# A change to a kernel

A Trainium2 kernel in raw Bass. Each change is traced through the code before it is run; then its result is given, and at the end why.

## The inputs

From the reference program:

~~~python
D_MODEL = 1024
BATCH = 1
SEQ = 256
DEPTH = 2
GRID_W = 64
CTX_LEN = 256
WIN_H = 8
WIN_W = 16
HD_A = 64
H_A = D_MODEL // 2 // HD_A
H_B = 4
DV_B = D_MODEL // 2 // H_B
DK_B = DV_B // 2
MLSTM_CHUNK = 64
HD_C = 128
H_C = D_MODEL // HD_C
KV_C = max(H_C // 4, 1)
Q_BLOCK = 128
ROPE_THETA = 10000.0
N_EXPERTS = 16
N_GROUPS = 4
EXP_PER_GROUP = N_EXPERTS // N_GROUPS
TOP_K = 2
D_FF_EXPERT = D_MODEL // 2
N_EVEN = (DEPTH + 1) // 2
N_ODD = DEPTH // 2
D_MIX = H_A * HD_A + H_B * DV_B
SIZES_EVEN = (H_A * HD_A, H_A * HD_A, H_A * HD_A,
              H_B * DK_B, H_B * DK_B, H_B * DV_B, H_B * DV_B, 4 * H_B)
D_IN_EVEN = sum(SIZES_EVEN)
SIZES_ODD = (H_C * HD_C, KV_C * HD_C, KV_C * HD_C)
D_IN_ODD = sum(SIZES_ODD)
EPS = 1e-6
NEG_BIG = -1e30
N_HEADS = 8
HEAD_DIM = 128
N_KV_HEADS = 2
ROPE_FRACTION_DIV = 4
ROPE_THETA_2 = 500000.0
IDX_HEADS = 8
IDX_DIM = 64
TOPK_MAX = 256
CONF_WIDTH = D_MODEL
CONF_KERNEL = 31
SC_WIDTH = D_MODEL
SC_KERNEL = 3
FFN_DIM = 2816
def setup_inputs(seed=0):
    out = dict(first_inputs(seed))
    for name, value in second_inputs(seed + 1).items():
        if name != "x":
            out[name + "_2"] = value
    return out
def setup_inputs(seed=0):
    import zlib
    import numpy as np
    out = dict(_drawn_inputs(seed))
    spreads = {}
    factors = {'na_q_norm_g': 8.0,
     'na_k_norm_g': 7.615,
     'na_rpb': 8.0,
     'gqa_q_norm_g': 5.25,
     'gqa_k_norm_g': 5.199,
     'q_norm_g_2': 5.98,
     'k_norm_g_2': 5.862,
     'conf_conv_b_2': 4.98,
     'conf_ln_b_2': 8.0,
     'ffn_conv_b_2': 4.958}
    for name, (base, spread) in spreads.items():
        noise = np.random.default_rng([zlib.crc32(name.encode()), seed]).standard_normal(out[name].shape)
        drawn = base * np.exp(spread * noise) if base else spread * noise
        out[name] = __import__('jax').numpy.asarray(drawn.astype(out[name].dtype))
    for name, factor in factors.items():
        out[name] = (out[name] * factor).astype(out[name].dtype)
    return out
~~~

## The kernel

This version passes the check below. Parts that the changes do not touch are left out, as marked.

~~~python
from contextlib import ExitStack
import numpy as np
import concourse.bass as bass
from concourse import mybir
F32 = mybir.dt.float32
BF16 = mybir.dt.bfloat16
ALU = mybir.AluOpType
ACT = mybir.ActivationFunctionType
AX = mybir.AxisListType.X
P = 128
D = 1024
KT = D // P
RING = 3
COLS = 512
EPS = 1e-6
BIG = 1e30
S_LAT = 256
S_CTX = 256
LT = S_LAT // P
CT = S_CTX // P
GRID_W = 64
ROWS = S_LAT // GRID_W
H_A, HD_A = 8, 64
H_B, DK_B, DV_B = 4, 64, 128
D_IN_EVEN = 3 * H_A * HD_A + 2 * H_B * DK_B + 2 * H_B * DV_B + 4 * H_B
AQ, AK, AV = 0, 512, 1024
MQ, MK, MV, MO, MG = 1536, 1792, 2048, 2560, 3072
MQ0, MK0, MV0, MO0, MG0 = 0, MK - MQ, MV - MQ, MO - MQ, MG - MQ
H_C, KV_C, HD_C = 8, 2, 128
N_EXP, N_GROUPS, EPG = 16, 4, 4
# ... lines 31 to 33 left out
CONF_K, SC_K = 31, 3
# ... lines 35 to 40 left out
class Signal:
# ... lines 42 to 48 stand in the diff
        serial[0] += 1
        return stack.enter_context(nc.sbuf_tensor(name, shape, dt))
    def signal(name):
        return Signal(ctx.enter_context(nc.semaphore(name)))
    bank = [ctx.enter_context(nc.psum_tensor(f"bank{i}", [P, COLS], F32)) for i in range(8)]
    ring = [sb(ctx, f"ring{i}", [P, KT * COLS]) for i in range(RING)]
    x = sb(ctx, "x", [P, 4, D])
    hT = sb(ctx, "hT", [P, KT, 512])
    ident = sb(ctx, "ident", [P, P])
    ones = sb(ctx, "ones", [P, P])
    eps_col = sb(ctx, "eps_col", [P, 1])
    stats = sb(ctx, "stats", [P, 3, 64])
# ... lines 61 to 67 stand in the diff
    bank_free_dve = signal("bank_free_dve")
    act_out = signal("act_out")
    dve_out = signal("dve_out")
# ... lines 71 to 74 left out
    probsT_ready = signal("probsT_ready")
    pv_ready = signal("pv_ready")
    head_stored = signal("head_stored")
    chunks = [0]
    block = ctx.enter_context(nc.Block())
    class Stage:
        def __init__(self):
            self.before = stage_done.n
            self.members = 0
# ... lines 84 to 87 left out
            def _(eng):
                if before:
                    eng.wait_ge(stage_done.sem, before)
                fn(eng)
                eng.drain()
                eng.sem_inc(stage_done.sem, 1)
        def tensor(self, fn):
            self._run(block.tensor, fn)
        def vector(self, fn):
            self._run(block.vector, fn)
        def scalar(self, fn):
            self._run(block.scalar, fn)
        def gpsimd(self, fn):
            self._run(block.gpsimd, fn)
        def end(self):
            stage_done.n += self.members
    def chunk(n):
        return ring[n % RING]
    def stream(parts):
        n0 = chunks[0]
        @block.sync
        def _(sp):
            for j, pieces in enumerate(parts):
# ... lines 111 to 114 left out
                for off, src in pieces:
# ... lines 116 to 120 left out
                    sp.dma_start(dst, src).then_inc(chunk_landed[n % RING].sem, 16)
# ... lines 122 to 126 left out
    used_at = {}
    def arrived(eng, n):
# ... lines 129 to 148 stand in the diff
        pool.drain()
# ... lines 150 to 176 stand in the diff
        @st.tensor
        def _(pe):
            for k in range(n_feat):
                if k >= 8:
                    pe.wait_ge(bank_free_act.sem, a0 + k - 7)
                for i in range(n_tok):
                    mm = pe.transpose(bank[k % 8][:, i * P:(i + 1) * P], src(i, k), ident[:, :])
                mm.then_inc(bank_full.sem, 1)
# ... lines 185 to 198 left out
    def linear(lhs, tiles, parts, evac, on="vector", side=None, accumulate=None, lead=None):
        g = accumulate or 1
        nt = len(tiles)
        f0, n0 = bank_full.n, chunks[0]
# ... lines 203 to 208 left out
        stream([pieces for _, _, pieces in parts])
        st = Stage()
# ... lines 211 to 250 left out
        on_vector, on_scalar = head_norm_programs(views, d, tmp)
        st = Stage()
# ... lines 253 to 255 left out
    def head_norm_programs(views, d, tmp):
        n = [v.shape[1] for v in views]
        at = [sum(n[:j]) for j in range(len(n))]
        total = sum(n)
        a0, d0 = act_out.n, dve_out.n
# ... lines 261 to 273 left out
        def on_scalar(act):
            act.wait_ge(dve_out.sem, d0 + 1)
            act.activation(stats[:, 1, 0:total], stats[:, 0, 0:total], ACT.Sqrt,
                           scale=1.0 / d, bias=eps_col[:, :]).then_inc(act_out.sem, 1)
# ... lines 278 to 292 stand in the diff
                    for lt, rhs, lo, start, stop in units[s][0]:
                        mm = pe.matmul(S[s % 2][:, lo:lo + rhs.shape[1]], lt, rhs,
# ... lines 295 to 305 left out
                if s >= 2:
# ... lines 307 to 311 left out
                    for j, v in enumerate(vs):
                        mm = pe.matmul(O[u % 2][:, 0:v.shape[1]], probsT[:, u % 2, j * P:(j + 1) * P],
                                       v, start=(j == 0), stop=(j == len(vs) - 1))
# ... lines 315 to 328 stand in the diff
                    if u >= 2:
                        dve.wait_ge(pv_ready.sem, v0 + u - 1)
                    dve.tensor_copy(probsT[:, u % 2, 0:units[u][1]],
                                    T[u % 2][:, 0:units[u][1]]).then_inc(probsT_ready.sem, 1)
# ... lines 333 to 338 stand in the diff
                        act.wait_ge(turned_ready.sem, t0 + s - 1)
                    act.activation(probs[:, s % 2, 0:units[s][1]], S[s % 2][:, 0:units[s][1]], ACT.Exp,
                                   bias=col[:, 0, s % 4:s % 4 + 1],
                                   accum_out=col[:, 2, s % 4:s % 4 + 1]).then_inc(probs_ready.sem, 1)
                if s >= 2:
# ... lines 344 to 347 left out
                    act.activation(dst, O[u % 2][:, 0:dst.shape[1]], ACT.Copy,
                                   scale=col[:, 3, u % 4:u % 4 + 1]).then_inc(head_stored.sem, 1)
        for sig in (scores_ready, max_ready, probs_ready, turned_ready, probsT_ready, pv_ready, head_stored):
            sig.n += n
# ... lines 352 to 418 stand in the diff
            out = []
            if n_ctx:
# ... lines 421 to 431 stand in the diff
            tmp = sb(mem, f"po{serial[0]}", [P, 2, COLS])
            def evac(eng, c, i, b):
                m, cols = tiles[i], slice(c * COLS, (c + 1) * COLS)
                t = tmp[:, i % 2, :]
                eng.drain()
# ... lines 437 to 444 left out
    def moe(l, tiles, gateb):
# ... lines 446 to 450 left out
        def sem(name):
            return ctx.enter_context(nc.semaphore(f"{name}{l}"))
# ... lines 453 to 695 left out
    def route(l, mem, rank, wgt, first, mine, iota, passes, nt, keep_rows):
        f0, a0 = bank_full.n, act_out.n
        sc = sb(mem, f"r_sc{l}", [P, nt, N_EXP])
# ... lines 699 to 705 left out
        before = sb(mem, f"r_before{l}", [P, P])
# ... lines 707 to 710 left out
        st = Stage()
# ... lines 712 to 724 left out
        def _(pe):
            for m in range(nt):
                for k in range(KT):
                    mm = pe.matmul(bank[m][:, 0:N_EXP], hT[:, k, m * P:(m + 1) * P], router_w[:, k, :],
                                   start=(k == 0), stop=(k == KT - 1))
            mm.then_inc(bank_full.sem, 1)
        @st.scalar
        def _(act):
            keep_rows(act)
            act.wait_ge(bank_full.sem, f0 + 1)
            for m in range(nt):
                act.activation(sc[:, m, :], bank[m][:, 0:N_EXP], ACT.Sigmoid)
        bank_full.n += 1
        st.end()
        st = Stage()
# ... lines 740 to 794 left out
        st = Stage()
        f0 = bank_full.n
# ... lines 797 to 806 left out
        def _(dve):
# ... lines 808 to 828 left out
            dve.drain()
# ... lines 830 to 836 stand in the diff
            with ExitStack() as m2:
                proj_a = sb(m2, "proj_a", [P, 4, MQ])
                bias = sb(m2, "na_bias", [P, LT, H_A, S_LAT])
# ... lines 840 to 842 left out
                for qr in range(ROWS):
                    b = qr % 2
                    for h in range(H_A):
                        at = h * n_r * n_c + (7 - qr) * n_c + 15 - 63
# ... lines 847 to 853 stand in the diff
                    widths = [min(COLS, hi - c) for c in starts]
                    def evac(eng, c, i, b, dst=dst, widths=widths):
# ... lines 856 to 878 stand in the diff
            pool.memset(flip[:, :], 0.0)
            pool.drain()
            for b in range(2):
                pool.affine_select(out=flip[:, 64 * b:64 * b + 64], in_=flip[:, 64 * b:64 * b + 64],
                                   compare_op=ALU.not_equal, fill=1.0, base=-(64 * b + 63),
# ... lines 884 to 895 stand in the diff
             lambda k: [(0, 512, gain[:, 0:1], 0.0)])
        turn(lambda i, k: proj[:, i, AK + k * P:AK + (k + 1) * P], lambda k: kT[:, k, :], 4, 4,
             lambda k: [(0, 512, gain[:, 1:2], 0.0)])
        units = []
        for h in range(H_A):
            hp = slice(64 * (h % 2), 64 * (h % 2) + 64)
            for m in range(4):
# ... lines 903 to 905 left out
                if m >= CT:
# ... lines 907 to 920 stand in the diff
# ... lines 921 to 927 left out
# ... lines 928 to 940 stand in the diff
# ... lines 941 to 976 left out
        def _(act):
            act.wait_ge(dve_out.sem, d0 + 1)
            act.activation(t1[:, :, :], t1[:, :, :], ACT.Exp, scale=-1.0)
            act.drain()
            act.activation(t1[:, :, :], t1[:, :, :], ACT.Ln, bias=1.0).then_inc(act_out.sem, 1)
# ... lines 982 to 984 left out
        st = Stage()
        @st.tensor
        def _(pe):
            for q in range(2):
                for t in range(4):
                    dst = bank[q][0:8, t * P:(t + 1) * P]
                    pe.matmul(dst, fw[:, t, q, :], ident[:, :], start=True, stop=False)
                    mm = pe.matmul(dst, bw[:, turned_tile[t], q, :], rev[:, :], start=False, stop=True)
                mm.then_inc(bank_full.sem, 1)
# ... lines 994 to 1009 left out
        st = Stage()
        f0, d0 = bank_full.n, dve_out.n
# ... lines 1012 to 1037 left out
        def _(act):
            act.wait_ge(dve_out.sem, d0 + 2)
            act.activation(colc[:, :, 2, :], colc[:, :, 2, :], ACT.Exp)
# ... lines 1041 to 1043 left out
        st = Stage()
        s0, m0, p0, x0, v0, h0 = (scores_ready.n, max_ready.n, probs_ready.n, probsT_ready.n, pv_ready.n,
                                  head_stored.n)
# ... lines 1047 to 1142 left out
        for sig, k in ((scores_ready, 4 * nr), (max_ready, nr), (probs_ready, 4 * nr), (probsT_ready, 4 * nr),
                       (pv_ready, nr), (head_stored, nr), (dve_out, 4 * nr)):
# ... lines 1145 to 1148 left out
        st = Stage()
        a0 = act_out.n
        @st.scalar
        def _(act):
            for m in range(4):
                act.activation(proj[:, m, MO0:MO0 + 512], proj[:, m, MO0:MO0 + 512], ACT.Sigmoid)\
# ... lines 1155 to 1160 stand in the diff
                dve.wait_ge(act_out.sem, a0 + m + 1)
# ... lines 1162 to 1168 stand in the diff
            kv = sb(mem, "gkv", [P, 4, 512])
            o = sb(mem, "go", [P, LT, D])
            w = rows(A["odd_w_in"][0])
            linear(lambda c, m, k: hT[:, k, m * P:(m + 1) * P], [2, 3],
                   [(KT, COLS, [(0, w[:, :, c * COLS:(c + 1) * COLS])]) for c in range(2)],
                   lambda eng, c, i, b: eng.activation(q[:, i, c * COLS:(c + 1) * COLS], b[:, :], ACT.Copy),
# ... lines 1175 to 1192 stand in the diff
            @st.vector
# ... lines 1194 to 1229 left out
    small = {}
    def load_second_block(mem):
        small["rope"] = sb(mem, "s_rope", [P, LT, 2, 16])
        small["ropei"] = sb(mem, "s_ropei", [P, LT, 2, 8])
        small["causal"] = sb(mem, "s_causal", [P, LT, S_LAT])
        loads = [(small["rope"][:, :, :, :], A["rope_seq"]), (small["ropei"][:, :, :, :], A["rope_idx"]),
                 (small["causal"][:, :, :], A["causal"])]
        for l in range(2):
# ... lines 1238 to 1240 left out
            loads += [(t["gcols"][:, 0, :], A["norm1_cols"][l]), (t["gcols"][:, 1, :], A["norm2_cols"][l]),
                      (t["cw"][:, :, :], A["conf_w"][l]), (t["sw"][:, :, :], A["sc_w"][l]),
                      (t["gain"][:, 0, :], A["q_norm_g_2"][l:l + 1, :].to_broadcast([P, HD_C])),
# ... lines 1244 to 1256 stand in the diff
                with ExitStack() as mem:
                    xn = sb(mem, f"h_xn{l}{v}", [P, LT, D])
# ... lines 1259 to 1283 left out
            normed(1)
# ... lines 1285 to 1291 stand in the diff
                if first:
                    return eng.tensor_tensor(merged[:, i, cols], b[:, :], gv, ALU.mult)
                eng.drain()
                eng.tensor_tensor(tmp[:, i, :], b[:, :], gv, ALU.mult)
                eng.drain()
# ... lines 1297 to 1300 left out
        f0, n0, fa, fd = bank_full.n, chunks[0], bank_free_act.n, bank_free_dve.n
# ... lines 1302 to 1304 left out
        st = Stage()
# ... lines 1306 to 1320 left out
        def _(act):
            for c in range(len(parts)):
                act.wait_ge(bank_full.sem, f0 + c + 1)
                evac_act(act, c, [bank[2 * (c % 4)], bank[2 * (c % 4) + 1]]).then_inc(bank_free_act.sem, 1)
        @st.vector
        def _(dve):
            for c in range(len(parts)):
                dve.wait_ge(bank_full.sem, f0 + c + 1)
                evac_dve(dve, c, [bank[2 * (c % 4)], bank[2 * (c % 4) + 1]], fa).then_inc(bank_free_dve.sem, 1)
        for sig in (bank_full, bank_free_act, bank_free_dve):
            sig.n += len(parts)
        st.end()
    def convolutions(l, mem, w_in, conf, sc, qkv, gates, hcol):
        PAD = 32
        glu = sb(mem, f"c_glu{l}", [P, KT, PAD + S_LAT])
        cx = sb(mem, f"c_cx{l}", [P, KT, 2 + S_LAT])
        tmp = sb(mem, f"c_tmp{l}", [P, 3, 2, COLS])
        cw, sw, vec = small[l]["cw"], small[l]["sw"], small[l]["vec"]
        st = Stage()
        @st.gpsimd
        def _(pool):
            pool.memset(glu[:, :, 0:PAD], 0.0)
            pool.memset(cx[:, :, 0:2], 0.0)
# ... lines 1344 to 1370 left out
        def evac(act, c, i, b):
            if c < 5:
                return act.activation(qkv[:, i, c * COLS:c * COLS + widths[c]], b[:, 0:widths[c]], ACT.Copy)
            return act.activation(gates[:, i, (c - 5) * COLS:(c - 4) * COLS], b[:, :], ACT.Sigmoid)
# ... lines 1375 to 1404 left out
        st = Stage()
        a0, f0, d0 = act_out.n, bank_full.n, dve_out.n
# ... lines 1407 to 1417 left out
        def _(pe):
            for f in range(KT):
                pe.matmul(bank[0][:, 0:S_LAT], ones[:, :], conf[:, f, :], start=(f == 0), stop=(f == KT - 1))
            for f in range(KT):
                pe.wait_ge(act_out.sem, a0 + f + 1)
                mm = pe.matmul(bank[1][:, 0:S_LAT], ones[:, :], sq[:, f, :], start=(f == 0), stop=(f == KT - 1))
            mm.then_inc(bank_full.sem, 1)
# ... lines 1425 to 1445 left out
    def sparse_attention(l, mem, qkv, o, conf_out, sc_out):
        gain, rope, ropei, causal = small[l]["gain"], small["rope"], small["ropei"], small["causal"]
        tmp = sb(mem, f"s_tmp{l}", [P, 2, 1280])
# ... lines 1449 to 1451 left out
        iqT = sb(mem, f"s_iqT{l}", [P, 4, 256])
# ... lines 1453 to 1462 stand in the diff
        def prepare(dve):
# ... lines 1464 to 1496 left out
        st = Stage()
        f0, a0, d0 = bank_full.n, act_out.n, dve_out.n
        jobs = [(i, h) for h in range(IDX_H) for i in range(LT)]
        @st.tensor
        def _(pe):
            for n, (i, h) in enumerate(jobs):
                if n >= 8:
                    pe.wait_ge(act_out.sem, a0 + n - 7)
                hp = slice(64 * (h % 2), 64 * (h % 2) + 64)
                pe.matmul(bank[n % 8][:, 0:S_LAT], iqT[hp, h // 2, i * P:(i + 1) * P], ikT[hp, 0, :],
                          start=True, stop=True).then_inc(bank_full.sem, 1)
        @st.scalar
        def _(act):
            for n, (i, h) in enumerate(jobs):
                act.wait_ge(bank_full.sem, f0 + n + 1)
                if n >= 4:
                    act.wait_ge(dve_out.sem, d0 + n - 3)
                act.activation(rel[:, n % 4, :], bank[n % 8][:, 0:S_LAT], ACT.Relu).then_inc(act_out.sem, 1)
# ... lines 1515 to 1548 left out
        units = []
# ... lines 1550 to 1597 left out
            def evac(eng, c, i, b):
                cols = slice(c * COLS, (c + 1) * COLS)
                return eng.tensor_tensor(x[:, tiles2[i], cols], b[:, :], x[:, tiles2[i], cols], ALU.add)
# ... lines 1601 to 1603 left out
    def feature_products_ffn(parts, evac_act, evac_dve, acc, s0, d0):
        f0, n0, fa, fd = bank_full.n, chunks[0], bank_free_act.n, bank_free_dve.n
# ... lines 1606 to 1608 left out
        st = Stage()
# ... lines 1610 to 1623 left out
        def _(act):
            for c in range(len(parts) + 1):
# ... lines 1626 to 1628 left out
                if c >= 1:
                    act.wait_ge(dve_out.sem, d0 + c)
                    g = acc[:, (c - 1) % 2, 0:2, :]
                    act.activation(g, g, ACT.Silu).then_inc(moe_silu.sem, 1)
        @st.vector
        def _(dve):
            for c in range(len(parts)):
                dve.wait_ge(bank_full.sem, f0 + c + 1)
                evac_dve(dve, c, [bank[2 * (c % 4)], bank[2 * (c % 4) + 1]], fa).then_inc(bank_free_dve.sem, 1)
# ... lines 1638 to 1679 stand in the diff
    qc, kc = np.arange(GRID_W)[:, None], np.arange(GRID_W)[None, :]
# ... lines 1681 to 1697 left out
def layouts(i):
# ... lines 1699 to 1702 left out
    def cols(v):
# ... lines 1704 to 1709 stand in the diff
    a["na_q_gain"] = np.tile(i["na_q_norm_g"][0], 2)[:, None]
    a["na_k_gain"] = np.tile(i["na_k_norm_g"][0], 2)[:, None]
    a["conf_w"], a["sc_w"], a["ffn_w"] = taps(i["conf_conv_w_2"]), taps(i["sc_conv_w_2"]), taps(i["ffn_conv_w_2"])
    a["conf_b"], a["ln_g"], a["ln_b"] = cols(i["conf_conv_b_2"]), cols(i["conf_ln_g_2"]), cols(i["conf_ln_b_2"])
# ... lines 1714 to 1720 stand in the diff
    nc = bacc.Bacc("TRN2", target_bir_lowering=False, num_devices=1)
    arrays, A = {}, {}
    for name, a in layouts({n: np.asarray(v) for n, v in inputs.items()}).items():
        arrays[f"in_{name}"] = a
        A[name] = nc.dram_tensor(f"in_{name}", a.shape, mybir.dt.from_np(a.dtype), kind="ExternalInput").ap()
# ... lines 1726 to 1729 left out
~~~

## The check

Each version is built for the chip and then run in the instruction-level simulator with its race detector on. The run must end, and the outputs must be finite and agree with the reference within bounds. A version can fail by a data race, a semaphore race, a deadlock, NaN or inf, wrong values, a read of memory that it has not written, or a refusal by the build. The simulator fills memory that was never written with NaN and refuses most reads of bytes that still belong to an earlier tile.

## Change 1, to the kernel above

~~~diff
--- before.py
+++ after.py
@@ -42,7 +42,7 @@
     def __init__(self, sem):
         self.sem = sem
         self.n = 0
-def build(nc, A, out, upto=None):
+def build(nc, A, out):
     ctx = ExitStack()
     serial = [0]
     def sb(stack, name, shape, dt=F32):
@@ -61,7 +61,6 @@
     chunk_landed = [signal(f"chunk_landed{i}") for i in range(RING)]
     chunk_used = signal("chunk_used")
     stage_done = signal("stage_done")
-    small_landed = signal("small_landed")
     out_landed = signal("out_landed")
     bank_full = signal("bank_full")
     bank_free_act = signal("bank_free_act")
@@ -129,20 +128,47 @@
         eng.wait_ge(chunk_landed[n % RING].sem, landed_at[n])
     def rows(w):
         return w.rearrange("(t p) n -> p t n", p=P)
-    _small = [0]
-    def load_small(pairs, wait=True):
-        st = Stage()
-        @st.scalar
-        def _(act):
-            for dst, src in pairs:
-                act.dma_start(dst, src).then_inc(small_landed.sem, 16)
-                small_landed.n += 16
-            if wait:
-                act.wait_ge(small_landed.sem, small_landed.n)
-        st.end()
+    silu_c = sb(ctx, "silu_c", [P, KT, 32])
+    cond = sb(ctx, "cond_cols", [P, KT, 2])
+    cond_of = sb(ctx, "cond_of", [P, 2])
+    router_w = sb(ctx, "router_w_sb", [P, KT, N_EXP])
+    router_b = sb(ctx, "router_b_sb", [P, N_EXP])
+    gcols = sb(ctx, "gcols", [P, 2, 2, KT])
+    bcols = sb(ctx, "bcols", [P, 2, 4 * KT])
+    modc = [sb(ctx, f"modc{l}", [P, 4 * KT, 2]) for l in range(2)]
+    na_gain = sb(ctx, "na_gain", [P, 2])
+    na_window = sb(ctx, "na_window", [P, GRID_W])
+    ml_gb = sb(ctx, "ml_gb", [P, 16])
+    ml_ng = hT[:, 2, :]
+    g_gain = sb(ctx, "g_gain", [P, 2, HD_C])
+    g_rope = sb(ctx, "g_rope", [P, LT, 2, HD_C // 2])
+    cond_landed, x_landed, params_landed = [signal(n) for n in ("cond_landed", "x_landed", "params_landed")]
+    ng_landed = signal("ng_landed")
+    bias_landed, second_landed, silu_ready = [signal(n) for n in ("bias_landed", "second_landed", "silu_ready")]
+    def load(eng, sig, pairs):
+        for dst, src in pairs:
+            eng.dma_start(dst, src).then_inc(sig.sem, 16)
+            sig.n += 16
     st = Stage()
+    @st.scalar
+    def _(act):
+        load(act, cond_landed, [(cond[:, :, :], A["cond"]), (cond_of[:, :], A["cond_of"])])
+        load(act, x_landed, [(x[:, CT:CT + LT, :], A["x"][0].rearrange("(m p) d -> p m d", p=P)),
+                             (x[:, 0:CT, :], A["ctx"][0].rearrange("(m p) d -> p m d", p=P))])
+        load(act, params_landed,
+             [(gcols[:, :, 0, :], A["norm_mix_cols"].rearrange("l p k -> p l k")),
+              (gcols[:, :, 1, :], A["norm_ffn_cols"].rearrange("l p k -> p l k")),
+              (bcols[:, :, :], A["ada_b_cols"].rearrange("l p k -> p l k")),
+              (router_w[:, :, :], rows(A["router_w"])),
+              (router_b[:, :], A["router_b"].unsqueeze(0).to_broadcast([P, N_EXP])),
+              (na_gain[:, 0:1], A["na_q_gain"]), (na_gain[:, 1:2], A["na_k_gain"]), (na_window[:, :], A["window"]),
+              (ml_gb[:, :], A["mlstm_gate_b"].to_broadcast([P, 16])),
+              (g_gain[:, 0, :], A["gqa_q_norm_g"].to_broadcast([P, HD_C])),
+              (g_gain[:, 1, :], A["gqa_k_norm_g"].to_broadcast([P, HD_C])),
+              (g_rope[:, :, :, :], A["rope_grid"])])
     @st.gpsimd
     def _(pool):
+        pool.memset(silu_c[:, :, :], 0.0)
         pool.memset(ident[:, :], 0.0)
         pool.memset(ones[:, :], 1.0)
         pool.memset(eps_col[:, :], EPS)
@@ -150,27 +176,28 @@
         pool.affine_select(out=ident[:, :], in_=ident[:, :], compare_op=ALU.not_equal, fill=1.0,
                            base=0, pattern=[[-1, P]], channel_multiplier=1)
     st.end()
-    load_small([(x[:, CT:CT + LT, :], A["x"][0].rearrange("(m p) d -> p m d", p=P)),
-                (x[:, 0:CT, :], A["ctx"][0].rearrange("(m p) d -> p m d", p=P))])
     def normalise(tiles, xn):
+        on_scalar, on_vector = normalise_programs(tiles, xn)
         st = Stage()
-        a0, d0 = act_out.n, dve_out.n
-        @st.scalar
-        def _(act):
+        st.scalar(on_scalar)
+        st.vector(on_vector)
+        st.end()
+    def normalise_programs(tiles, xn):
+        a0 = act_out.n
+        def on_scalar(act):
             for i, m in enumerate(tiles):
                 act.activation(xn[:, i, :], x[:, m, :], ACT.Square, accum_out=stats[:, 0, i:i + 1])
             act.drain()
             act.activation(stats[:, 1, 0:len(tiles)], stats[:, 0, 0:len(tiles)], ACT.Sqrt,
                            scale=1.0 / D, bias=eps_col[:, :]).then_inc(act_out.sem, 1)
-        @st.vector
-        def _(dve):
+        def on_vector(dve):
             dve.wait_ge(act_out.sem, a0 + 1)
             dve.reciprocal(stats[:, 2, 0:len(tiles)], stats[:, 1, 0:len(tiles)])
             dve.drain()
             for i, m in enumerate(tiles):
                 dve.tensor_scalar(xn[:, i, :], x[:, m, :], stats[:, 2, i:i + 1], None, ALU.mult)
         act_out.n = a0 + 1
-        st.end()
+        return on_scalar, on_vector
     def turn(src, dst, n_tok, n_feat, mods=None):
         st = Stage()
         f0, a0 = bank_full.n, bank_free_act.n
@@ -278,15 +305,17 @@
         act_out.n += 1
         dve_out.n += 1
         return on_vector, on_scalar
-    def attend(units, probs, probsT, col):
+    def attend(units, probs, probsT, col, beside=None):
         st = Stage()
         n = len(units)
         s0, m0, p0, t0 = scores_ready.n, max_ready.n, probs_ready.n, turned_ready.n
         pt0, v0, h0 = probsT_ready.n, pv_ready.n, head_stored.n
-        S, T, O = bank[0:2], bank[2:4], bank[4:6]
+        S, T, O = bank[0:2], bank[2:4], [bank[4][:, 0:256], bank[4][:, 256:512]]
         @st.tensor
         def _(pe):
             for s in range(n + 2):
+                if beside:
+                    beside.on_tensor(pe, s)
                 if s < n:
                     if s >= 2:
                         pe.wait_ge(probs_ready.sem, p0 + s - 1)
@@ -315,14 +344,16 @@
                     mm.then_inc(pv_ready.sem, 1)
         @st.vector
         def _(dve):
-            for s in range(n + 1):
+            for s in range(n + 2):
+                if beside:
+                    beside.on_vector(dve, s)
                 if s < n:
                     dve.wait_ge(scores_ready.sem, s0 + s + 1)
                     dve.tensor_reduce(col[:, 1, s % 4:s % 4 + 1], S[s % 2][:, 0:units[s][1]], AX, ALU.max)
                     dve.drain()
                     dve.tensor_scalar(col[:, 0, s % 4:s % 4 + 1], col[:, 1, s % 4:s % 4 + 1], -1.0, None,
                                       ALU.mult).then_inc(max_ready.sem, 1)
-                if s >= 1:
+                if 1 <= s <= n:
                     u = s - 1
                     dve.wait_ge(turned_ready.sem, t0 + u + 1)
                     dve.reciprocal(col[:, 3, u % 4:u % 4 + 1], col[:, 2, u % 4:u % 4 + 1])
@@ -333,6 +364,8 @@
         @st.scalar
         def _(act):
             for s in range(n + 2):
+                if beside:
+                    beside.on_scalar(act, s)
                 if s < n:
                     act.wait_ge(max_ready.sem, m0 + s + 1)
                     if s >= 2:
@@ -352,67 +385,128 @@
         st.end()
     def wait_value(sig):
         return sig.n
-    silu_c = sb(ctx, "silu_c", [P, KT, 2])
-    router_w = sb(ctx, "router_w_sb", [P, KT, N_EXP])
-    router_b = sb(ctx, "router_b_sb", [P, N_EXP])
-    load_small([(silu_c[:, :, :], A["cond"]),
-                (router_w[:, :, :], rows(A["router_w"])),
-                (router_b[:, :], A["router_b"].unsqueeze(0).to_broadcast([P, N_EXP]))])
-    st = Stage()
-    @st.scalar
-    def _(act):
-        act.activation(silu_c[:, :, :], silu_c[:, :, :], ACT.Silu)
-    st.end()
-    def ada(l, modc, gateb, gcols):
+    ada_rows, ada_copied, ada_summed, ada_kept = [signal(f"ada_{n}") for n in ("rows", "copied", "summed", "kept")]
+    ADA_ROWS, ADA_SUMS = 5, (6, 7)
+    mod_kind = [(0, False), (1, False), (0, True), (2, False), (3, False), (1, True)]
+    class Modulation:
+        def __init__(self, todo, part, gates):
+            self.todo, self.part, self.gates = todo, part, gates
+            self.r0, self.s0 = ada_rows.n, ada_summed.n
+            self.n0 = chunks[0]
+            self.first = [0]
+            for l, c in todo:
+                self.first.append(self.first[-1] + (2 - l if mod_kind[c // 2][1] else 1))
+            for f in range(len(todo)):
+                used_at[self.n0 + f] = (ada_rows, self.r0 + f + 1)
+            stream([[(0, rows(A["ada_w"][l])[:, :, c * COLS:(c + 1) * COLS])] for l, c in todo])
+            ada_rows.n += len(todo)
+            ada_copied.n += len(todo)
+            ada_summed.n += self.first[-1]
+            ada_kept.n += self.first[-1]
+        def product(self, pe, f):
+            if f:
+                pe.wait_ge(ada_copied.sem, self.r0 + f)
+            arrived(pe, self.n0 + f)
+            wt = chunk(self.n0 + f)[:, :].rearrange("p (k n) -> p k n", k=KT)
+            for k in range(KT):
+                g = 32 * (k % 4)
+                mm = pe.matmul(bank[ADA_ROWS][g:g + 32, :], silu_c[:, k, :], wt[:, k, :], start=(k < 4), stop=(k >= 4))
+            mm.then_inc(ada_rows.sem, 1)
+        def add_up(self, pe, f):
+            l, c = self.todo[f]
+            pe.wait_ge(ada_copied.sem, self.r0 + f + 1)
+            rows_of = self.part[f % 2]
+            for n in range(self.first[f], self.first[f + 1]):
+                if n >= 2:
+                    pe.wait_ge(ada_kept.sem, self.s0 + n - 1)
+                b = bank[ADA_SUMS[n % 2]]
+                if mod_kind[c // 2][1]:
+                    cond = n - self.first[f]
+                    mm = pe.matmul(b[:, :], cond_of[:, cond:cond + 1].to_broadcast([P, P]), rows_of, start=True, stop=True)
+                else:
+                    for q in range(4):
+                        mm = pe.matmul(b[:, 2 * q:2 * q + 2], rows_of[:, q * P:(q + 1) * P], cond_of[:, :], start=True,
+                                       stop=True)
+                mm.then_inc(ada_summed.sem, 1)
+        def copy(self, act, f):
+            act.wait_ge(ada_rows.sem, self.r0 + f + 1)
+            if f >= 2:
+                act.wait_ge(ada_summed.sem, self.s0 + self.first[f - 1])
+            act.activation(self.part[f % 2], bank[ADA_ROWS][:, :], ACT.Copy).then_inc(ada_copied.sem, 1)
+        def keep(self, dve, f):
+            l, c = self.todo[f]
+            v, gate = mod_kind[c // 2]
+            for n in range(self.first[f], self.first[f + 1]):
+                dve.wait_ge(ada_summed.sem, self.s0 + n + 1)
+                b = bank[ADA_SUMS[n % 2]]
+                if gate:
+                    g = self.gates[l][:, v, n - self.first[f], c % 2 * COLS:(c % 2 + 1) * COLS]
+                    dve.tensor_tensor(g, b[:, :], g, ALU.add).then_inc(ada_kept.sem, 1)
+                    continue
+                j = 4 * (c % 2)
+                mc = modc[l][:, v * KT + j:v * KT + j + 4, :]
+                dve.tensor_tensor(mc, b[:, 0:8].rearrange("p (q s) -> p q s", s=2),
+                                  bcols[:, l, v * KT + j:v * KT + j + 4].unsqueeze(2).to_broadcast([P, 4, 2]),
+                                  ALU.add).then_inc(ada_kept.sem, 1)
+                if v % 2:
+                    dve.drain()
+                    dve.scalar_tensor_tensor(mc, mc, 1.0, gcols[:, l, v // 2, j:j + 4].unsqueeze(2)
+                                             .to_broadcast([P, 4, 2]), ALU.add, ALU.mult)
+    class Beside:
+        def __init__(self, what, at):
+            self.what, self.at = what, at
+        def on_tensor(self, pe, s):
+            for f, at in enumerate(self.at):
+                if s == at + 1:
+                    self.what.add_up(pe, f)
+            for f, at in enumerate(self.at):
+                if s == at:
+                    self.what.product(pe, f)
+        def on_scalar(self, act, s):
+            for f, at in enumerate(self.at):
+                if s == at:
+                    self.what.copy(act, f)
+        def on_vector(self, dve, s):
+            for f, at in enumerate(self.at):
+                if s == at + 2:
+                    self.what.keep(dve, f)
+    def begin():
         with ExitStack() as mem:
-            mod = sb(mem, f"mod{l}", [2, 6 * D])
-            load_small([(mod[s:s + 1, :], A["ada_b"][l:l + 1, :]) for s in range(2)]
-                       + [(gcols[:, 0, :], A["norm_mix_cols"][l]), (gcols[:, 1, :], A["norm_ffn_cols"][l])])
-            w = A["ada_w"][l].rearrange("(t p) n -> p t n", p=P)
-            def evac(eng, c, i, b):
-                cols = slice(c * COLS, (c + 1) * COLS)
-                return eng.tensor_tensor(mod[:, cols], b[0:2, :], mod[:, cols], ALU.add)
-            linear(lambda c, m, k: silu_c[:, k, :], [0],
-                   [(KT, COLS, [(0, w[:, :, c * COLS:(c + 1) * COLS])]) for c in range(6 * D // COLS)], evac)
+            xn = sb(mem, "xn_first", [P, 4, D])
+            part = sb(mem, "ada_part_first", [P, 2, COLS])
+            on_scalar, on_vector = normalise_programs(list(range(4)), xn)
+            first = Modulation([(0, c) for c in range(4)], [part[:, b, :] for b in range(2)], None)
             st = Stage()
-            f0, a0 = bank_full.n, bank_free_act.n
+            @st.scalar
+            def _(act):
+                act.wait_ge(cond_landed.sem, cond_landed.n)
+                act.activation(silu_c[:, :, 0:2], cond[:, :, :], ACT.Silu).then_inc(silu_ready.sem, 1)
+                act.wait_ge(x_landed.sem, x_landed.n)
+                on_scalar(act)
+                for f in range(4):
+                    first.copy(act, f)
+            @st.vector
+            def _(dve):
+                on_vector(dve)
+                dve.wait_ge(params_landed.sem, params_landed.n)
+                for f in range(4):
+                    first.keep(dve, f)
             @st.tensor
             def _(pe):
-                for v, part in enumerate((0, 1, 3, 4)):
-                    for k in range(KT):
-                        j = v * KT + k
-                        mm = pe.transpose(bank[0][:, 2 * j:2 * j + 2],
-                                          mod[:, part * D + k * P:part * D + (k + 1) * P], ident[0:2, 0:2])
-                mm.then_inc(bank_full.sem, 1)
-                for g, part in enumerate((2, 5)):
-                    for s in range(2):
-                        for half in range(2):
-                            j = 1 + (g * 2 + s) * 2 + half
-                            if j == 8:
-                                pe.wait_ge(bank_free_act.sem, a0 + 1)
-                            mm = pe.matmul(bank[j % 8][:, :], ident[0:2, s:s + 1].to_broadcast([2, P]),
-                                           mod[:, part * D + half * COLS:part * D + (half + 1) * COLS],
-                                           start=True, stop=True)
-                            mm.then_inc(bank_full.sem, 1)
-            @st.scalar
-            def _(act):
-                act.wait_ge(bank_full.sem, f0 + 1)
-                act.activation(modc[:, :, :], bank[0][:, 0:64], ACT.Copy).then_inc(bank_free_act.sem, 1)
-                for j in range(1, 9):
-                    act.wait_ge(bank_full.sem, f0 + 1 + j)
-                    g, s, half = (j - 1) // 4, (j - 1) // 2 % 2, (j - 1) % 2
-                    act.activation(gateb[:, g, s, half * COLS:(half + 1) * COLS], bank[j % 8][:, :], ACT.Copy)
-            @st.vector
-            def _(dve):
-                dve.wait_ge(bank_free_act.sem, a0 + 1)
-                for v in range(2):
-                    sc = modc[:, (2 * v + 1) * KT:(2 * v + 2) * KT, :]
-                    dve.scalar_tensor_tensor(sc, sc, 1.0, gcols[:, v, :].unsqueeze(2).to_broadcast([P, KT, 2]),
-                                             ALU.add, ALU.mult)
-            bank_full.n += 9
-            bank_free_act.n += 1
+                pe.wait_ge(silu_ready.sem, 1)
+                for f in range(5):
+                    if f < 4:
+                        first.product(pe, f)
+                    if f:
+                        first.add_up(pe, f - 1)
             st.end()
+            turned(modc[0], 0, list(range(4)), xn)
     def modulated(modc, v, tiles):
+        with ExitStack() as mem:
+            xn = sb(mem, f"xn{serial[0]}", [P, len(tiles), D])
+            normalise(tiles, xn)
+            turned(modc, v, tiles, xn)
+    def turned(modc, v, tiles, xn):
         n_ctx = sum(m < CT for m in tiles)
         def mods(k):
             sh, sc = modc[:, 2 * v * KT + k, :], modc[:, (2 * v + 1) * KT + k, :]
@@ -421,11 +515,8 @@
                 out.append((0, n_ctx * P, sc[:, 1:2], sh[:, 1:2]))
             out.append((n_ctx * P, len(tiles) * P, sc[:, 0:1], sh[:, 0:1]))
             return out
-        with ExitStack() as mem:
-            xn = sb(mem, f"xn{serial[0]}", [P, len(tiles), D])
-            normalise(tiles, xn)
-            turn(lambda i, k: xn[:, i, k * P:(k + 1) * P], lambda k: hT[:, k, 0:len(tiles) * P],
-                 len(tiles), KT, mods)
+        turn(lambda i, k: xn[:, i, k * P:(k + 1) * P], lambda k: hT[:, k, 0:len(tiles) * P],
+             len(tiles), KT, mods)
     def project_out(o, w, tiles, gateb, g):
         turn(lambda i, k: o[:, i, k * P:(k + 1) * P], lambda k: hT[:, k, 0:len(tiles) * P], len(tiles), KT)
         with ExitStack() as mem:
@@ -830,7 +921,8 @@
             dve.tensor_copy(passes[:, :], few[:, 1:2])
         bank_full.n += 1
         st.end()
-    def even_mixer(gateb):
+    def even_mixer(gates):
+        gateb = gates[0]
         with ExitStack() as mem:
             omix = sb(mem, "omix", [P, 4, D])
             proj_m = sb(mem, "proj_m", [P, 4, D_IN_EVEN - MQ])
@@ -847,7 +939,13 @@
                         src = bass.AP(tensor=rpb.tensor, offset=at, ap=[[1, GRID_W], [n_c, ROWS], [1, GRID_W]])
                         dst = bias[64 * b:64 * b + 64, qr // 2, h, :].rearrange("p (r c) -> p r c", c=GRID_W)
                         loads.append((dst, src))
-                load_small(loads, wait=False)
+                loads += [(gates[0][:, g, s, :], A["ada_b"][0:1, p * D:(p + 1) * D].to_broadcast([P, D]))
+                          for g, p in enumerate((2, 5)) for s in range(2)]
+                loads += [(gates[1][:, g, 0, :], A["ada_b"][1:2, p * D:(p + 1) * D].to_broadcast([P, D]))
+                          for g, p in enumerate((2, 5))]
+                st = Stage()
+                st.scalar(lambda act: load(act, bias_landed, loads))
+                st.end()
                 w = rows(A["even_w_in"][0])
                 for dst, lo, hi in ((proj_m, MQ, D_IN_EVEN), (proj_a, 0, MQ)):
                     starts = list(range(lo, hi, COLS))
@@ -856,23 +954,20 @@
                         return eng.activation(dst[:, i, c * COLS:c * COLS + widths[c]], b[:, 0:widths[c]], ACT.Copy)
                     linear(lambda c, m, k: hT[:, k, m * P:(m + 1) * P], range(4),
                            [(KT, n, [(0, w[:, :, c:c + n])]) for c, n in zip(starts, widths)], evac, on="scalar")
-                neighbourhood(m2, proj_a, omix, bias)
+                neighbourhood(m2, proj_a, omix, bias, gates)
             with ExitStack() as m2:
                 mlstm(m2, proj_m, omix)
             project_out(omix, A["even_w_out"][0], list(range(4)), gateb, 0)
-    def neighbourhood(mem, proj, omix, bias):
+    def neighbourhood(mem, proj, omix, bias, gates):
         with ExitStack() as early:
             tmp = sb(early, "na_tmp", [P, 2, 1024])
             head_norm([proj[:, m, 0:1024].rearrange("p (n d) -> p n d", d=HD_A) for m in range(4)], HD_A, tmp)
         qT = sb(mem, "na_qT", [P, 4, 512])
         kT = sb(mem, "na_kT", [P, 4, 512])
-        gain = sb(mem, "na_gain", [P, 2])
+        gain, window = na_gain, na_window
         flip = sb(mem, "na_flip", [P, P])
-        window = sb(mem, "na_window", [P, GRID_W])
-        probs = sb(mem, "na_probs", [P, 2, 512])
-        probsT = sb(mem, "na_probsT", [P, 2, 512])
+        probs, probsT = proj[:, 0:2, AQ:AQ + 512], proj[:, 0:2, AK:AK + 512]
         col = sb(mem, "na_col", [P, 3 + 1, 4])
-        load_small([(gain[:, 0:1], A["na_q_gain"]), (gain[:, 1:2], A["na_k_gain"]), (window[:, :], A["window"])])
         st = Stage()
         @st.gpsimd
         def _(pool):
@@ -884,12 +979,14 @@
                                    pattern=[[1, 64]], channel_multiplier=1)
         @st.vector
         def _(dve):
+            dve.wait_ge(bias_landed.sem, bias_landed.n)
             for t in range(LT):
                 for h in range(H_A):
                     v = bias[:, t, h, :].rearrange("p (r c) -> p r c", c=GRID_W)
                     dve.tensor_tensor(v, v, window[:, :].unsqueeze(1).to_broadcast([P, ROWS, GRID_W]), ALU.add)
         @st.scalar
         def _(act):
+            load(act, ng_landed, [(ml_ng, A["mlstm_norm_g"].to_broadcast([P, H_B * DV_B]))])
             act.mul(gain[:, 0:1], gain[:, 0:1], HD_A ** -0.5)
         st.end()
         turn(lambda i, k: proj[:, i, AQ + k * P:AQ + (k + 1) * P], lambda k: qT[:, k, :], 4, 4,
@@ -907,14 +1004,16 @@
                     mms.append((flip[:, :], bias[:, m - CT, h, :], 256, False, True))
                 units.append((mms, n, [proj[:, j, AV + h * HD_A:AV + (h + 1) * HD_A] for j in range(n // P)],
                               omix[:, m, h * HD_A:(h + 1) * HD_A]))
-        attend(units, probs, probsT, col)
+        rest = Modulation([(0, c) for c in range(4, 12)] + [(1, c) for c in range(12)],
+                          [hT[:, b, :] for b in range(2)], gates)
+        attend(units, probs, probsT, col, Beside(rest, [1 + 8 * f // 5 for f in range(len(rest.todo))]))
     def mlstm(mem, proj, omix):
         qT = sb(mem, "ml_qT", [P, 2, 512])
         kT = sb(mem, "ml_kT", [P, 2, 512])
         vaug = sb(mem, "ml_v", [P, 4, H_B, DV_B + 1])
         cap = sb(mem, "ml_cap", [P, 2, 4, 512], BF16)
         rev = sb(mem, "ml_rev", [P, P])
-        gb = sb(mem, "ml_gb", [P, 16])
+        gb, ng = ml_gb, ml_ng
         g = sb(mem, "ml_g", [P, 4, 16])
         t1 = sb(mem, "ml_t1", [P, 4, 16])
         fw = sb(mem, "ml_fw", [P, 4, 2, 8])
@@ -928,13 +1027,10 @@
         w_t = sb(mem, "ml_w", [P, 2, 512])
         pT = sb(mem, "ml_pT", [P, 2, 4, 512])
         den = sb(mem, "ml_den", [P, 2, 4])
-        ng = sb(mem, "ml_ng", [P, H_B * DV_B])
         turned_tile = [1, 0, 3, 2]
         turn(lambda i, k: proj[:, i, MQ0 + k * P:MQ0 + (k + 1) * P], lambda k: qT[:, k, :], 4, 2,
              lambda k: [(0, 512, DK_B ** -0.5, 0.0)])
         turn(lambda i, k: proj[:, i, MK0 + k * P:MK0 + (k + 1) * P], lambda k: kT[:, k, :], 4, 2)
-        load_small([(gb[:, :], A["mlstm_gate_b"].to_broadcast([P, 16])),
-                    (ng[:, :], A["mlstm_norm_g"].to_broadcast([P, H_B * DV_B]))])
         st = Stage()
         a0, d0, f0 = act_out.n, dve_out.n, bank_full.n
         @st.gpsimd
@@ -1155,6 +1251,7 @@
                     .then_inc(act_out.sem, 1)
         @st.vector
         def _(dve):
+            dve.wait_ge(ng_landed.sem, ng_landed.n)
             dve.tensor_tensor(hm, hm, ng[:, :].unsqueeze(1).to_broadcast([P, 4, 512]), ALU.mult)
             dve.drain()
             for m in range(4):
@@ -1162,7 +1259,8 @@
                 dve.tensor_tensor(omix[:, m, 512:1024], omix[:, m, 512:1024], proj[:, m, MO0:MO0 + 512], ALU.mult)
         act_out.n += 4
         st.end()
-    def odd_mixer(gateb):
+    def odd_mixer(gates):
+        gateb = gates[1]
         with ExitStack() as mem:
             nq = H_C * HD_C
             q = sb(mem, "gq", [P, LT, nq])
@@ -1175,18 +1273,15 @@
                    on="scalar")
             linear(lambda c, m, k: hT[:, k, m * P:(m + 1) * P], range(4), [(KT, COLS, [(0, w[:, :, nq:nq + COLS])])],
                    lambda eng, c, i, b: eng.activation(kv[:, i, :], b[:, :], ACT.Copy), on="scalar")
-            gain = sb(mem, "g_gain", [P, 2, HD_C])
-            rope = sb(mem, "g_rope", [P, LT, 2, HD_C // 2])
+            gain, rope = g_gain, g_rope
             tmp = sb(mem, "g_tmp", [P, 2, 1024])
             qT = sb(mem, "g_qT", [P, H_C, 256])
             kT = sb(mem, "g_kT", [P, KV_C, 512])
             probs = sb(mem, "g_probs", [P, 2, 512])
             probsT = sb(mem, "g_probsT", [P, 2, 512])
             col = sb(mem, "g_col", [P, 4, 4])
-            load_small([(gain[:, 0, :], A["gqa_q_norm_g"].to_broadcast([P, HD_C])),
-                        (gain[:, 1, :], A["gqa_k_norm_g"].to_broadcast([P, HD_C])),
-                        (rope[:, :, :, :], A["rope_grid"])])
             qv = [q[:, i, :].rearrange("p (n d) -> p n d", d=HD_C) for i in range(LT)]
+            small["issue"]()
             kvv = [kv[:, i, 0:256].rearrange("p (n d) -> p n d", d=HD_C) for i in range(4)]
             head_norm(qv + kvv, HD_C, tmp)
             st = Stage()
@@ -1244,13 +1339,23 @@
                       (t["gain"][:, 1, :], A["k_norm_g_2"][l:l + 1, :].to_broadcast([P, HD_C])),
                       (t["fw"][:, :, :], A["ffn_w"][l]), (t["fb"][:, :], A["ffn_b"][l])]
             loads += [(t["vec"][:, j, :], A[n][l]) for j, n in enumerate(("conf_b", "ln_g", "ln_b"))]
-        load_small(loads, wait=False)
+        before = stage_done.n
+        def issue():
+            @block.sync
+            def _(sp):
+                sp.wait_ge(stage_done.sem, before)
+                load(sp, second_landed, loads)
+        small["issue"] = issue
     def hybrid(l):
         def tok(m):
             return slice((m - CT) * P, (m - CT + 1) * P)
         def hcol(c, m, k):
             return hT[:, k, tok(m)]
         w_in = rows(A["w_in_2"][l])
+        if l == 0:
+            st = Stage()
+            st.scalar(lambda act: act.wait_ge(second_landed.sem, second_landed.n))
+            st.end()
         with ExitStack() as lay:
             gcols = small[l]["gcols"]
             def normed(v):
@@ -1285,7 +1390,7 @@
             feed_forward(l)
     def branch_out(l, merged, gates, g, lhs, w, first, lead=None, side=None):
         with ExitStack() as mem:
-            tmp = sb(mem, f"bo{l}{g}", [P, 2, COLS])
+            tmp = x[:, 0, :].rearrange("p (j n) -> p j n", j=2)
             def evac(eng, c, i, b):
                 cols = slice(c * COLS, (c + 1) * COLS)
                 gv = gates[:, i, g * D + c * COLS:g * D + (c + 1) * COLS]
@@ -1453,10 +1558,9 @@
         ikT = sb(mem, f"s_ikT{l}", [P, 1, 256])
         score = sb(mem, f"s_score{l}", [P, LT, S_LAT])
         mask = sb(mem, f"s_mask{l}", [P, LT, S_LAT])
-        rel = sb(mem, f"s_rel{l}", [P, 4, S_LAT])
+        rel = hT[:, 0:4, S_LAT:2 * S_LAT]
         top = sb(mem, f"s_top{l}", [P, LT, 8])
-        probs = sb(mem, f"s_probs{l}", [P, 2, 256])
-        probsT = sb(mem, f"s_probsT{l}", [P, 2, 256])
+        probs, probsT = hT[:, 4:6, S_LAT:2 * S_LAT], hT[:, 6:8, S_LAT:2 * S_LAT]
         col = sb(mem, f"s_col{l}", [P, 4, 4])
         qk = [qkv[:, i, 0:1280].rearrange("p (n d) -> p n d", d=HD_C) for i in range(LT)]
         norm_vector, norm_scalar = head_norm_programs(qk, HD_C, tmp)
@@ -1638,42 +1742,29 @@
         for sig in (bank_full, bank_free_act, bank_free_dve, dve_out, moe_silu):
             sig.n += len(parts)
         st.end()
-    def first_layer(l):
+    def first_layer(l, gates):
+        if l:
+            modulated(modc[l], 0, list(range(4)))
+        (even_mixer, odd_mixer)[l](gates)
+        tiles = list(range(4)) if l == 0 else [2, 3]
+        modulated(modc[l], 1, tiles)
+        moe(l, tiles, gates[l])
+    def program():
+        begin()
+        gates = [None, sb(ctx, "gateb1", [P, 2, 1, D])]
         with ExitStack() as mem:
-            modc = sb(mem, f"modc{l}", [P, 4 * KT, 2])
-            gateb = sb(mem, f"gateb{l}", [P, 2, 2, D])
-            gcols = sb(mem, f"gcols{l}", [P, 2, KT])
-            ada(l, modc, gateb, gcols)
-            modulated(modc, 0, list(range(4)))
-            if upto == f"mod{l}":
-                return
-            (even_mixer, odd_mixer)[l](gateb)
-            if upto == f"mix{l}":
-                return
-            tiles = list(range(4)) if l == 0 else [2, 3]
-            modulated(modc, 1, tiles)
-            moe(l, tiles, gateb)
-    def program():
-        for l in range(2):
-            if l == 1:
-                load_second_block(ctx)
-            first_layer(l)
-            if upto in (f"mod{l}", f"mix{l}", f"moe{l}"):
-                return
+            gates[0] = sb(mem, "gateb0", [P, 2, 2, D])
+            first_layer(0, gates)
+        load_second_block(ctx)
+        first_layer(1, gates)
         for l in range(2):
             hybrid(l)
-            if upto == f"hyb{l}":
-                return
     program()
     @block.sync
     def _(sp):
         sp.wait_ge(stage_done.sem, stage_done.n)
         sp.dma_start(out[0].rearrange("(m p) d -> p m d", p=P), x[:, 2:4, :]).then_inc(out_landed.sem, 16)
-        if upto:
-            sp.dma_start(upto_out.rearrange("(m p) d -> p m d", p=P), x[:, 0:2, :]).then_inc(out_landed.sem, 16)
-            sp.wait_ge(out_landed.sem, 32)
-        else:
-            sp.wait_ge(out_landed.sem, 16)
+        sp.wait_ge(out_landed.sem, 16)
     ctx.close()
 def constants():
     c = {}
@@ -1704,6 +1795,8 @@
         return v.reshape(v.shape[0], -1, P).transpose(0, 2, 1)
     def taps(v):
         return v.reshape(v.shape[0], v.shape[1], -1, P).transpose(0, 3, 2, 1)
+    a["cond_of"] = np.tile(np.eye(32, 2, dtype=np.float32), (4, 1))
+    a["ada_b_cols"] = cols(i["ada_b"].reshape(2, 6, D)[:, [0, 1, 3, 4]].reshape(2, 4 * D))
     a["cond"] = np.stack([i["c"][0].reshape(KT, P).T, i["c_ctx"].reshape(KT, P).T], axis=-1)
     a["norm_mix_cols"], a["norm_ffn_cols"] = cols(i["norm_mix_g"]), cols(i["norm_ffn_g"])
     a["norm1_cols"], a["norm2_cols"] = cols(i["norm1_g_2"]), cols(i["norm2_g_2"])
@@ -1714,7 +1807,6 @@
     a["ffn_b"] = cols(i["ffn_conv_b_2"])
     a.update(constants())
     return {n: np.ascontiguousarray(v) for n, v in a.items()}
-upto_out = None
 def kernel(**inputs):
     from concourse import bacc
     from concourse.bass_utils import run_bass_kernel_spmd
~~~

### Trace

1. Hunks, in order.
- `upto`, `small_landed` and `load_small` go. New buffers in `ctx`: `silu_c` (now 32 wide), `cond`, `cond_of`, `gcols`, `bcols`, `modc`, gains, `g_rope`; `ml_ng` is `hT[:, 2, :]`. New landing semaphores.
- `normalise` is split into programs.
- `attend`: O becomes two halves of bank 4, `beside` hooks are added, and the vector loop runs to n+2.
- `ada` becomes `Modulation`/`Beside` on banks 5, 6, 7. `begin` and `turned` are new.
- `even_mixer`: the gates are seeded with `ada_b` by DMA. `neighbourhood`: probs and probsT lie in `proj`; the rest of the modulation runs beside attention with `hT[:, 0:2]`.
- `mlstm` and `odd_mixer` use the global parameters. The second block loads from sync.
- `branch_out` tmp becomes `x[:, 0, :]`. Sparse rel/probs/probsT go in `hT[:, :, 256:512]`.
- `program` and the host arrays change.

2. Initial loads. `cond_landed` ends at 32, `x_landed` at 32, `params_landed` at 12·16 = 192. Each has its own semaphore and each wait takes the full total, so no partial DMA count can meet it. The vector reads x after `act_out` a0+1, and the scalar engine waited for `x_landed` before that. The pool's memset of `silu_c` is a stage earlier than the Silu into columns 0:2, and PE waits for `silu_ready` 1.

3. Product arithmetic. k = 0..7 goes to g = 32·(k%4): k=0 and k=4 share partitions 0-31, k=3 and k=7 share 96-127. `start=(k < 4)` opens each quadrant once. Does the start of k=1 clear k=0's bits in bank 5? The Trainium skill's PSUM page makes the zero region bank × written quadrants, so it does not. Each output has M=32 and fills its quadrant; rows 2-31 hold zeros from the padded `silu_c`. All 128 partitions are therefore written before the scalar copy.

4. Sums. `cond_of` is eye(32,2) tiled four times, so a K=128 product adds the four partial rows. The shift/scale form gives [128,2] at columns 2q, four single start/stop products in disjoint columns; cleared bits do not alter finished data. The gate form broadcasts one column into 128 stationary columns and gives [128,512], exactly one bank. `bcols` has 32 columns in order v·8+k, matching `[0, 1, 3, 4]`; `mod_kind` maps parts 0,1,3,4 to v = 0..3 and 2,5 to gates 0,1. Scale gets `(1+m)*g` after a drain. Correct.

5. `begin` order: PE p0, p1, a0, p2, a1, p3, a2, a3. p1 waits copied 1; copy(2) waits summed first[1]=1, given by a0; a2 (n=2) waits kept 1. Every wait points back. `used_at` ties chunk release to the last product matmul. The body of `stream` that consumes it is left out.

6. Beside schedule. There are 20 jobs with at = 1,2,4,5,7,9,...,31, all distinct. Attention has 32 units, so s runs 0..33; job 19 has its product at 31, sum at 32, keep at 33, and the vector loop now reaches 33. Can it lock? At s=2 PE does a(0) needing copy(0), which ACT does at the start of s=1 after p(0). Consecutive jobs: PE a(1) at s=3 may need kept sums of job 0, which DVE keeps at the start of its s=3. DVE's s=2 needs scores 2 and turned 1, both issued by PE in s=2. For a layer-0 gate with sums n, n+1, the second needs only n-1, which belongs to the previous job. The middle is the same and the last keep needs sums from s=32. No cycle.

7. DVE's `if 1 <= s <= n` gives u = 0..31 as before, so probsT counts are unchanged.

8. O in bank 4. ACT reads O[u] after `pv_ready` for u. Could PE write O[u+1], the other half of that bank, at that time? At s=5 ACT issues exp(5), then the copy of u=3. PE at s=6 waits at most for exp(5) before its transposes, then writes u=4. The lines with the PV waits (307 to 311) are left out. No printed wait orders the copy of u=3 before the write of u=4. The bytes differ (columns 0:256 against 256:512), and a reuse two units later is the case a two-slot scheme must guard. The start of u=4 clears bits but not the finished data of u=3. The skill's PSUM page nevertheless calls a simultaneous PE write and ACT read in one bank × quadrant a collision. This remains possible: the copy follows exp(5) directly while PE first does its transposes, so the two are usually apart in time.

9. Aliases in layer 0. probs and probsT cover Q and K columns 0:1024 of `proj`, already turned into qT and kT by earlier stages; V starts at 1024. `hT` rows 0 and 1 carry ada parts and row 2 carries the norm gain; the projections that read `hT` ended stages before. DVE in mlstm waits `ng_landed` 16 before use. mlstm's omitted lines could touch `hT`; printed ones do not.

10. Gates. `bias_landed` covers bias and all six gate loads and is waited for by DVE in a stage before the first gate keep. gates[1] has one condition and `2 - l` = 1 sum for l=1. The in-place add has one PSUM input and one SBUF input, which is legal.

11. Space in neighbourhood, bytes. Base: ring 49152, x 16384, hT 16384, ident+ones 1024, eps 4, stats 768 = 83716. New parameters: 1024+64+8+512+64+128+256+512+8+256+64+1024+1024 = 4944, giving 88660. Gates 8192+16384 = 113236. omix 16384, proj_m 24832, proj_a 24576, bias 16384 = 195412. qT+kT 16384, flip 512, col 64 = 212372. The limit is about 208 KiB (about 212,800): about 400 bytes remain. The earlier na_tmp (8192) peaks at 203604. Totals in mlstm and moe cannot be formed.

12. Second block. Its tiles lie where gateb0 was; sync waits `stage_done` at `before`, taken after layer 0. The hybrid opens with a stage waiting for all of `second_landed`. Hybrid tokens use `hT` columns 0:256, so columns 256:512 are free for rel (rows 0-3), probs (4-5) and probsT (6-7). x tile 0 is context, while layer 1's moe and the final store use tiles 2 and 3, so tmp in `x[:, 0, :]` harms nothing printed.

13. Weighing. Arithmetic, waits and the one countable space sum close. The riskiest new access is the PE write into one half of bank 4 beside ACT's read of the other: bytes are disjoint and finished data survives the start, but bank-level exclusion is not closed by a printed wait. If anything fails first it should be that; a space refusal in an unseen part ranks next. The forecast is a pass, with the bank conflict as the main doubt.

Verdict before the run: it passes the check (chance of passing: 66 in 100).

### Result

The version failed with a data race.

~~~text
PsumBankConflict: PSUM bank conflict (core 0): PE WRITE(bank4) and the earlier Activation READ(bank4) both use PSUM bank 4, partitions 0-31, and nothing orders them: the earlier instruction is Activation instruction #125 and engine PE is only synchronized with Activation instructions through #124.
Prior Instruction I-1869 : ACT Activation wait:S[pv_ready]>=1 out=[dt.float32@omix_set:[[4096, 128], [1, 64]]] in=[dt.float32@bank4_set:[[512, 128], [1, 64]], 0, dt.float32@na_col_set+12:[[16, 128], [1, 1]], 0] func=ActivationFunctionType.Copy  update:S[head_stored]++1
Current Instruction I-888 :  PE Matmult wait:S[probsT_ready]>=2 out=[dt.float32@bank4_set+256:[[512, 128], [1, 64]]] in=[dt.float32@proj_a_set+1024:[[6144, 128], [1, 64]], dt.float32@proj_a_set+2048:[[6144, 128], [1, 128]]] start_tensor_calc=True stop_tensor_calc=False tile_size=(128, 128) tile_position=(0, 0) 
~~~

## Trying a fix

Step 8 found it. The message shows u=0 and u=1: ACT #125 reads `bank4` columns 0:64 after `pv_ready>=1`; PE writes from column 256 after `probsT_ready>=2`, ordered only through #124. PE must wait for `head_stored` of unit u-1, since banks 5, 6, 7 serve the modulation.

~~~diff
--- before.py
+++ after.py
@@ -339,4 +339,6 @@
                         pe.wait_ge(head_stored.sem, h0 + u - 1)
                     vs = units[u][2]
+                    if u >= 1:
+                        pe.wait_ge(head_stored.sem, h0 + u)
                     for j, v in enumerate(vs):
                         mm = pe.matmul(O[u % 2][:, 0:v.shape[1]], probsT[:, u % 2, j * P:(j + 1) * P],
~~~

The copy of unit u-1 raises `head_stored` to h0 + u, so it ends before PE opens unit u in the same bank. ACT issues that copy in its step s-1, needing only PE work of steps up to s-1, so the wait closes no cycle. All three attentions share the line. A second fault behind this one, in the left-out parts or the space totals, is the remaining risk. Chance of passing: 82 in 100.

The patched version passed the check.

The run confirms that the reported pair is now ordered and that the added wait closes no cycle; the patched version was not run on a chip. The patch cures the fault and gives up the overlap of one unit's products with the copy of the unit before. "All three attentions share the line" guesses at left-out calls. In a call without `beside`, `O` could use banks 4 and 5 instead.

## Why change 1 failed

Exclusion goes by bank and 32-partition quadrant, not by bytes, as the Trainium skill's PSUM page has it. Before the change `O = bank[4:6]` put adjacent units in different banks, so the lack of a wait between them did no harm. The older wait for `h0 + u - 1`, whose line stands in the diff of the try, reaches only the copy of unit u-2. A chip could be harmed: that page measures wrong reads and error 1004 when a TensorE write and a ScalarE read meet at disjoint columns. Whether they meet in time here is not run.

The trace in hindsight. Step 8 went wrong. It found the pair and the rule, and then discounted them because "the two are usually apart in time". The race detector asks for an ordering, so usual timing could not close the doubt. Step 8 had itself set ACT's order, exp and then copy, beside a PE wait that reaches at most the exp; so far as the lines are printed, that leaves PE's knowledge one instruction short. Its remark that a reuse two units later is the case to guard holds for two slots in two banks, not for two slots on the same quadrants of one bank. Step 13 then called bank exclusion "not closed" and still forecast a pass.

Step 6's "No cycle" was argued from a few trips, and the transposes' own waits, in lines left out, were not walked. The failing run did not test that claim. The patched version ran to its end with one more wait in the same loop, which bears the claim out.

To carry over. When two slots of a ping-pong in PSUM are moved into one bank and the same 32-partition quadrants, look for a wait that orders one engine's access to one slot against another engine's access to the other, reads and writes alike, since disjoint columns do not separate them; a step that finds no such wait is a finding and not a doubt to be weighed by timing.
